# A change to a kernel

A Trainium2 kernel in raw Bass. Each change is traced through the code before it is run; then its result is given, and at the end why.

## The inputs

From the reference program:

~~~python
D_MODEL = 1024
BATCH = 1
SEQ = 256
DEPTH = 2
CTX_LEN = 256
GRID_W = 64
N_HEADS = 8
HEAD_DIM = 64
ATT_W = N_HEADS * HEAD_DIM
WIN_ROWS = 8
WIN_COLS = 16
HY_W = 512
HY_ORDER = 2
HY_SHORT = 3
HY_EMB = 33
HY_BANDS = (HY_EMB - 1) // 2
HY_FILT = 64
HY_DECAY_TARGET = 1e-2
HY_FAST_PCT = 0.3
HY_SLOW_PCT = 1.5
HY_MAX_DECAY = math.log(HY_DECAY_TARGET) / HY_FAST_PCT
HY_MIN_DECAY = math.log(HY_DECAY_TARGET) / HY_SLOW_PCT
HY_DECAY_SHIFT = 0.05
PROJ_W = 3 * ATT_W + 3 * HY_W + 2 * D_MODEL
D_FF = 2816
N_EXPERTS = 8
TOP_K = 2
N_DENSE = (DEPTH + 1) // 2
N_MOE = DEPTH // 2
N_MOD = 6
EPS = 1e-6
kernel_name = "hybrid_na_hyena_moe_dit_block"
_drawn_inputs = setup_inputs
def setup_inputs(seed: int = 0) -> dict:
    key = jax.random.key(seed)
    ks = jax.random.split(key, 32)
    f32 = jnp.float32
    def nrm(k, shape, s):
        return s * jax.random.normal(k, shape, f32)
    D = D_MODEL
    return {
        'x': nrm(ks[0], (BATCH, SEQ, D), 1.0),
        'c': nrm(ks[1], (BATCH, D), 1.0),
        'ctx': nrm(ks[2], (BATCH, CTX_LEN, D), 1.0),
        'c_ctx': nrm(ks[3], (D,), 1.0),
        'w_mod': nrm(ks[4], (DEPTH, D, N_MOD * D), 0.5 * D ** -0.5),
        'b_mod': nrm(ks[5], (DEPTH, N_MOD * D), 0.02),
        'norm1_g': 1.0 + nrm(ks[6], (DEPTH, D), 0.02),
        'norm2_g': 1.0 + nrm(ks[7], (DEPTH, D), 0.02),
        'w_in': nrm(ks[8], (DEPTH, D, PROJ_W), D ** -0.5),
        'rpb': nrm(ks[9], (DEPTH, N_HEADS, 2 * WIN_ROWS - 1, 2 * WIN_COLS - 1), 0.1),
        'hy_conv_w': nrm(ks[10], (DEPTH, HY_SHORT, 3 * HY_W), HY_SHORT ** -0.5),
        'hy_conv_b': nrm(ks[11], (DEPTH, 3 * HY_W), 0.02),
        'hy_w1': nrm(ks[12], (DEPTH, HY_EMB, HY_FILT), HY_EMB ** -0.5),
        'hy_b1': nrm(ks[13], (DEPTH, HY_FILT), 0.1),
        'hy_w2': nrm(ks[14], (DEPTH, HY_FILT, HY_FILT), HY_FILT ** -0.5),
        'hy_b2': nrm(ks[15], (DEPTH, HY_FILT), 0.1),
        'hy_w3': nrm(ks[16], (DEPTH, HY_FILT, HY_ORDER * HY_W), 0.05 * HY_FILT ** -0.5),
        'hy_freq': 1.0 + nrm(ks[17], (DEPTH, 2, HY_FILT), 0.02),
        'hy_bias': nrm(ks[18], (DEPTH, HY_ORDER, HY_W), 0.5),
        'w_pa': nrm(ks[19], (DEPTH, ATT_W, D), ATT_W ** -0.5),
        'w_pb': nrm(ks[20], (DEPTH, HY_W, D), HY_W ** -0.5),
        'w_o': nrm(ks[21], (DEPTH, D, D), D ** -0.5),
        'ffn_w1': nrm(ks[22], (N_DENSE, D, D_FF), D ** -0.5),
        'ffn_w3': nrm(ks[23], (N_DENSE, D, D_FF), D ** -0.5),
        'ffn_w2': nrm(ks[24], (N_DENSE, D_FF, D), D_FF ** -0.5),
        'moe_router': nrm(ks[25], (N_MOE, D, N_EXPERTS), D ** -0.5),
        'moe_w1': nrm(ks[26], (N_MOE, N_EXPERTS, D, D_FF), D ** -0.5),
        'moe_w3': nrm(ks[27], (N_MOE, N_EXPERTS, D, D_FF), D ** -0.5),
        'moe_w2': nrm(ks[28], (N_MOE, N_EXPERTS, D_FF, D), D_FF ** -0.5),
        'final_g': 1.0 + nrm(ks[29], (D,), 0.02),
    }
def setup_inputs(seed=0):
    import zlib
    import numpy as np
    out = dict(_drawn_inputs(seed))
    spreads = {}
    factors = {'norm1_g': 6.966,
     'norm2_g': 15.917,
     'rpb': 48.185,
     'hy_conv_b': 8.0,
     'hy_b1': 3.435,
     'hy_b2': 2.899,
     'hy_freq': 8.0,
     'final_g': 8.87}
    for name, (base, spread) in spreads.items():
        noise = np.random.default_rng([zlib.crc32(name.encode()), seed]).standard_normal(out[name].shape)
        drawn = base * np.exp(spread * noise) if base else spread * noise
        out[name] = __import__('jax').numpy.asarray(drawn.astype(out[name].dtype))
    for name, factor in factors.items():
        out[name] = (out[name] * factor).astype(out[name].dtype)
    return out
~~~

## The kernel

This version passes the check below. Parts that the changes do not touch are left out, as marked.

~~~python
import math
from contextlib import ExitStack
import numpy as np
import concourse.bass as bass
from concourse import mybir
F32 = mybir.dt.float32
R32 = mybir.dt.float32r
U32 = mybir.dt.uint32
ALU = mybir.AluOpType
ACT = mybir.ActivationFunctionType
AX = mybir.AxisListType.X
P = 128
D = 1024
DK = D // P
L = 256
TOK = 2 * L
PROJ = 5120
ATT_W, HY_W = 512, 512
OFF_U, OFF_GA, OFF_GB = 1536, 3072, 4096
HEADS, HD = 8, 64
GRID, WIN = 64, 16
RPB_R, RPB_C = 15, 31
FF = 2816
FK = FF // P
NE = 8
BLK = 256
NB = FF // BLK
NFFT = 384
BINS = 96
# ... lines 30 to 41 left out
MOD_U, U_U, QKV_U, MERGE_U, WO_U, UP_U, DOWN_U = 24, 6, 6, 12, 4, 22, 16
MRING = 4
MCH = 48
MTRIPS = MOD_U // MRING
MODB, MTB = 4, 5
SHIFT1, SCALE1, GATE1, SHIFT2, SCALE2, GATE2 = range(6)
# ... lines 48 to 54 left out
    base, n = [{}, {}], 0
# ... lines 56 to 59 left out
        for name, count in stages:
# ... lines 61 to 63 left out
def build(nc, t, out):
    base, n_units = unit_bases()
    top = ExitStack()
    with top:
        def sem(name):
            return top.enter_context(nc.semaphore(name))
        def sb(stack, name, shape, dt=F32):
            return stack.enter_context(nc.sbuf_tensor(name, shape, dt))
        X = sb(top, "x_residual", [P, DK, TOK])
        small = sb(top, "small_inputs", [P, N_SMALL])
        def part_of(name, spec=None, **sizes):
# ... lines 75 to 78 left out
        ident = part_of("ident")
        flip = part_of("flip")
        bmod = part_of("b_mod")
        g1 = part_of("norm1_g", "p (l k) -> p l k", l=2)
# ... lines 83 to 91 left out
        mod = sb(top, "modulation", [P, 2 * MCH, 2])
        na1 = sb(top, "norm1_scale", [P, DK, 2])
        na2 = sb(top, "norm2_scale", [P, DK, 2])
        rs = sb(top, "rms", [P, TOK])
        mrow = rs[:, 0:BLK]
        sq = sb(top, "squares", [P, 2, TOK])
        act1 = sb(top, "filter_act", [P, L])
        PS = top.enter_context(nc.psum_tensor("psum", [P, 8, 512], F32))
        st = ExitStack()
        raw = sb(st, "raw_units", [P, 2, 2048])
        WH = sb(st, "units_hi", [P, 2, 2048], R32)
        WL = sb(st, "units_lo", [P, 2, 2048], R32)
        m1 = ExitStack()
        mring = sb(m1, "mod_units", [P, MRING, 2048])
        m1.close()
        HH = sb(st, "h_hi", [P, DK, TOK], R32)
        HL = sb(st, "h_lo", [P, DK, TOK], R32)
        def place(name, kb, shape, dt=F32):
            with ExitStack() as here:
                if kb:
                    sb(here, "gap_" + name, [P, int(kb * 256)])
                return sb(here, name, shape, dt)
        spec = place("filter_spectra", 0, [BINS, 2, 5, HY_W])
        dftf = place("dft_forward", 20, [P, 2, 4 * BINS])
        dfti = place("dft_inverse", 23, [BINS, 4, L])
        UV = place("hyena_v", 27, [P, 4, TOK])
        UX = [place("hyena_x1", 35, [P, 4, TOK]), place("hyena_x2", 43, [P, 4, TOK])]
        mlp = place("filter_mlp", 35, [P, N_MLP])
        arg = place("sine_argument", 37, [P, 2, L])
# ... lines 121 to 130 stand in the diff
        VT = place("tokens_major", 51, [P, 2, HY_W])
        Y = place("product_spectrum", 59, [BINS, 4, HY_W])
        pt = place("product_terms", 75, [BINS, 2, HY_W])
# ... lines 134 to 138 left out
        bias = place("att_bias", 59, [P, HEADS, 6 * GRID])
        mask = place("att_mask", 71, [P, 6 * GRID])
        S = place("scores", 73, [P, 2, TOK])
# ... lines 142 to 152 left out
        MDH = place("mid_hi", 0, [P, FK, TOK], R32)
        MDL = place("mid_lo", 44, [P, FK, TOK], R32)
# ... lines 155 to 166 left out
        mo_h = sb(mt, "moe_h", [P, DK, L])
# ... lines 168 to 190 left out
        tri = sb(mo, "before", [P, P])
# ... lines 192 to 194 left out
        x_in = sem("x_in")
        mlp_in, tap_in, dft_in = sem("mlp_in"), sem("tap_in"), sem("dft_in")
# ... lines 197 to 200 left out
        unit_done = sem("unit_done")
        evac = sem("evac")
        dve_chain = sem("dve_chain")
# ... lines 204 to 209 stand in the diff
        setup_done = sem("setup_done")
        f_pe, f_po, f_ac, f_dv = (sem("f_" + s) for s in ("pe", "po", "ac", "dv"))
        n_sq, n_pe, n_rt = sem("n_sq"), sem("n_pe"), sem("n_rt")
        n_t, n_hi, n_lo = sem("n_t"), sem("n_hi"), sem("n_lo")
# ... lines 214 to 217 left out
        a_on, a_ot, a_hi, a_lo = (sem("a_" + s) for s in ("on", "ot", "hi", "lo"))
        a_flip, a_bias = sem("a_flip"), sem("a_bias")
        m_sig, m_sum, m_hi, m_lo = (sem("m_" + s) for s in ("sig", "sum", "hi", "lo"))
        up_silu, up_mid, up_hi, up_lo = (sem("up_" + s) for s in ("silu", "mid", "hi", "lo"))
# ... lines 222 to 233 left out
        def mslot(l, i, n):
            if l or i == 0:
                return mring[:, n, :]
            if n < MRING - 1:
                return mslots[n][:]
            return mslot1[:] if i == 1 else mslot2[:]
        evb, n = [{}, {}], 0
# ... lines 241 to 246 left out
        norm_c0 = [0, 0, 0, L, L]
        items_before = [0, 16, 32, 48, 56]
        block = top.enter_context(nc.Block())
        @block.sync
        def _(sp):
            def load(u, s, dst, src):
                sp.dma_start(dst, src).then_inc(raw_in[s], 16)
            def free(u):
                if not isinstance(u, int) or u >= 2:
                    sp.wait_ge(lo_done, u - 1)
            def unit(w, u):
# ... lines 258 to 281 stand in the diff
                    with sp.Fori(0, U_U // 2) as i:
                        for s in range(2):
                            free(b["u"] + 2 * i + s)
                            load(0, s, raw[:, s, :], unit(t["w_in"][l], 2 * i + (OFF_U // BLK + s)))
# ... lines 286 to 299 left out
                if l == 0:
                    with sp.Fori(0, NB) as i:
                        for s, w in enumerate(("ffn_w1", "ffn_w3")):
                            free(b["up"] + 2 * i + s)
                            load(0, s, raw[:, s, :], unit(t[w], i))
                    def down_loads(i):
# ... lines 306 to 321 stand in the diff
                with sp.Fori(0, NE) as e:
                    E0 = g * NE + e
                    for j, (kind, b) in enumerate(ORDER):
                        sp.wait_ge(e_lo, NU + NU * E0 + slot_before(j, RAW) + 1)
                        src = unit((t["moe_w1"], t["moe_w3"], t["moe_w2"])[kind], e * NB + b)
                        sp.dma_start(eraw[:, j % RAW, :], src).then_inc(e_in[j % RAW], 16)
            experts(0)
            sp.wait_ge(flag_ready, 1)
            with sp.If(sp.value_load(overi[0:1, 0:1], min_val=0, max_val=1) == 1):
                experts(1)
            sp.wait_ge(o_ready, DK)
            sp.dma_start(out.rearrange("(k p) t -> p k t", p=P), X[:, :, L:TOK]).then_inc(out_done, 16)
            sp.wait_ge(out_done, 16)
        @block.gpsimd
        def _(pool):
            def load(dst, src, s):
                pool.dma_start(dst, src).then_inc(s, 16)
# ... lines 339 to 352 stand in the diff
            def sine_argument(j):
                pool.wait_ge(f_ac, 2 * j + 1)
                a = arg[:, j, :]
                link(TS(a, a, mlp[:, FB_AT + 2 * j + 1:FB_AT + 2 * j + 2], None, ALU.mult))
# ... lines 357 to 363 left out
                sine_argument(j)
            for l in range(2):
                if l == 1:
# ... lines 367 to 374 stand in the diff
                rp = t["rpb"]
                for h in range(HEADS):
                    for half in range(2):
                        first = ((l * HEADS + h) * RPB_R + 5 - half) * RPB_C + WIN - GRID
                        src = bass.AP(rp.tensor, first, [[1, GRID], [RPB_C, 6], [1, GRID]])
                        load(bias[half * GRID:(half + 1) * GRID, h, :].rearrange("p (r c) -> p r c", r=6), src, bias_in)
            pool.wait_ge(unit_done, n_units)
# ... lines 382 to 384 left out
        def _(act):
            A = nc.scalar.activation
            def hi(u, s, half):
                act.wait_ge(raw_in[s], 16 * half + 16)
                if not isinstance(u, int) or u >= 2:
                    act.wait_ge(unit_done, u - 1)
                A(WH[:, s, :], raw[:, s, :], ACT.Copy).then_inc(hi_done, 1)
            def ahead(b, n, s):
                u = b + n + 2
                half = (u - s) // 2 if isinstance(u, int) else None
                hi(u, s, half)
# ... lines 396 to 439 stand in the diff
            att_n = att_q = 0
            for l in range(2):
# ... lines 442 to 454 stand in the diff
                    act.wait_ge(unit_done, b["u"] + n + 1)
                    for j in range(2):
                        m = 2 * n + j
                        A((UV, *UX)[m // 4][:, m % 4, c0:TOK], PS[:, 2 * (n % 2) + j, c0:TOK], ACT.Identity,
                          bias=cb[:, l, m:m + 1], scale=cw[:, l, 1, m:m + 1]).then_inc(c_ac, 1)
# ... lines 460 to 495 left out
                mb = 4 * l
                if l == 0:
                    act.nop().then_inc(m_sig, 1)
                with act.Fori(0, 2) as i:
                    for n in range(6):
                        pair, kind = n // 3, n % 3
                        ahead_loop(b["merge"], i, 6, n)
                        act.wait_ge(unit_done, b["merge"] + 6 * i + n + 1)
                        if kind < 2:
                            act.wait_ge(m_lo, mb + 2 * i + pair + 1)
                            dst = sga if kind == 0 else sgb
                            A(dst[:, :, c0:TOK], PS[:, 2 * kind:2 * kind + 2, c0:TOK], ACT.Sigmoid).then_inc(m_sig, 1)
# ... lines 508 to 517 stand in the diff
                    with act.Fori(0, NB) as i:
                        ahead_loop(b["up"], i, 2, 0)
                        act.wait_ge(unit_done, b["up"] + 2 * i + 1)
                        act.wait_ge(up_lo, i + 1)
                        A(sq[:, :, :], PS[:, 0:2, :], ACT.Silu).then_inc(up_silu, 1)
# ... lines 523 to 531 stand in the diff
                    norm_hi(3, SHIFT2, RH)
            for c in range(2):
                act.wait_ge(r_mask, c + 1)
                A(gt[:, c, 1:2], gt[:, c, 0:1], ACT.Exp).then_inc(r_ev, 1)
            for c in range(2):
                for hf in range(2):
                    act.wait_ge(h_tr, 2 * c + hf + 1)
                    A(mo_ht[:, c, hf * 512:(hf + 1) * 512], PS[:, 2 * c + hf, :], ACT.Copy).then_inc(h_ev, 1)
# ... lines 540 to 584 left out
                expert(NE - 1, True)
                act.wait_ge(sc_ev, 4 + 4 * NE * (g + 1))
            experts(0)
# ... lines 588 to 594 stand in the diff
            TT, TS, STT = V_.tensor_tensor, V_.tensor_scalar, V_.scalar_tensor_tensor
            chain = Chain(dve, dve_chain)
            link = chain.link
            def lo(u, s):
                dve.wait_ge(hi_done, u + 1)
# ... lines 600 to 606 stand in the diff
                turned = PS[:, MTB, 0:BLK].rearrange("p (j n x) -> p n j x", j=2, n=MRING)[:, :, :, 0:2]
                TT(mod[:, m, :].rearrange("p (n j) s -> p n j s", j=2), turned,
                   bmod[:, m].rearrange("p (n j) -> p n j", j=2).unsqueeze(3).to_broadcast([P, MRING, 2, 2]),
                   ALU.add).then_inc(md_out, 1)
# ... lines 611 to 622 stand in the diff
                    k, s = todo[j]
                    it = first + j
                    dve.wait_ge(n_hi, it + 1 if q < 3 else first + 2 * (j + 1))
                    dst = slice(0, L) if q == 3 else slice(s * L, (s + 1) * L)
                    STT(hl[:, k, dst], sq[:, it % 2, 0:L], mod[:, mb + k, s:s + 1],
                        hh[:, k, dst].bitcast(F32), ALU.add, ALU.subtract).then_inc(n_lo, 1)
                for j, (k, s) in enumerate(todo):
                    it = first + j
                    if j >= 2:
                        dve.wait_ge(n_lo, it - 1)
                    STT(sq[:, it % 2, 0:L], X[:, k, s * L:(s + 1) * L], scale[:, k, s:s + 1],
# ... lines 634 to 641 stand in the diff
            V_.memset(eps[:], EPS).then_inc(setup_done, 1)
            dve.sem_inc(evac, 2)
            dve.wait_ge(setup_done, 3)
            conv_items = conv_c = 0
            att_n = att_q = 0
            for l in range(2):
                b = base[l]
                c0 = 0 if l == 0 else L
                ns = 2 - l
                def decayed(l):
                    dve.wait_ge(f_pe, 11 * l + 3)
# ... lines 653 to 659 stand in the diff
                        link(STT(scale[:, :, s], mod[:, MCH * l + which * DK:MCH * l + (which + 1) * DK, s], 1.0,
# ... lines 661 to 674 stand in the diff
                    for j in range(2):
                        m = 2 * n + j
# ... lines 677 to 680 left out
                        link(STT(row[:, sl, 1:L], pv[:, sl, 0:L - 1], cw[:, l, 0, m:m + 1],
                                 row[:, sl, 1:L], ALU.mult, ALU.add))
                        last = STT(row[:, sl, 0:L - 1], pv[:, sl, 1:L], cw[:, l, 2, m:m + 1],
# ... lines 684 to 690 stand in the diff
                dve.wait_ge(evac, evb[l]["qkv"])
                for o in range(2):
                    for s in range(l, 2):
# ... lines 694 to 711 left out
                        cols = slice(s * L, (s + 1) * L)
# ... lines 713 to 771 left out
                with dve.Fori(0, 2) as i:
                    chain.enter(i, 2, 2)
                    for n in range(6):
                        pair, kind = n // 3, n % 3
                        lo(b["merge"] + 6 * i + n + 2, n % 2)
                        if kind == 2:
                            q = 4 * l + 2 * i + pair
                            dve.wait_ge(unit_done, b["merge"] + 6 * i + n + 1)
# ... lines 780 to 782 left out
                            TT(sga[:, :, c0:TOK], sga[:, :, c0:TOK], sgb[:, :, c0:TOK], ALU.add).then_inc(m_sum, 1)
                            dve.wait_ge(m_hi, q + 1)
                            mm = bass.ds(2 * (2 * i + pair), 2)
# ... lines 786 to 793 stand in the diff
                            m = 2 * n + j
                            cols = slice(s * L, (s + 1) * L)
# ... lines 796 to 801 stand in the diff
                        dve.nop().then_inc(credit, 1)
                    with dve.Fori(0, NB) as i:
                        lo(b["up"] + 2 * i + 2, 0)
                        lo(b["up"] + 2 * i + 3, 1)
                        dve.wait_ge(up_silu, i + 2)
                        dve.wait_ge(unit_done, b["up"] + 2 * i + 2)
                        TT(sq[:, :, :], sq[:, :, :], PS[:, 2:4, :], ALU.mult).then_inc(up_mid, 1)
# ... lines 809 to 832 stand in the diff
                    TT(RTL[:], router, RTH[:].bitcast(F32), ALU.subtract).then_inc(r_split, 1)
                    norm_lo(3, SHIFT2, na2, RH, RL)
            for c in range(2):
# ... lines 836 to 840 left out
                TT(gt[:, c, 0:1], tv[:, c, 1:2], tv[:, c, 0:1], ALU.subtract).then_inc(r_mask, 1)
# ... lines 842 to 932 left out
        def _(pe):
            MM, TR = nc.tensor.matmul, nc.tensor.transpose
            def mm3(o, wh, wl, xh, xl, first, last):
                MM(o, wh, xh, start=first, stop=False)
                MM(o, wh, xl, start=False, stop=False)
                return MM(o, wl, xh, start=False, stop=last)
            def ready(u):
                pe.wait_ge(lo_done, u + 1)
            def cols(s, k, j):
                a = k * BLK + j * P
                return slice(a, a + P)
            def features(s, banks, c0, xh, xl, ks=range(DK), wk=None):
                for j in range(2):
                    for n, k in enumerate(ks):
                        w = n if wk is None else wk + n
# ... lines 948 to 956 stand in the diff
                if l or i:
                    pe.wait_ge(md_row, MTRIPS * l + i)
                rows = P // MRING
# ... lines 960 to 966 stand in the diff
                            pe.wait_ge(m_in[n], 16)
                        last = MM(PS[n * rows:(n + 1) * rows, MODB, 0:BLK], svec[:, k, :],
                                  mslot(l, i, n)[:, k * BLK:(k + 1) * BLK], start=k == 0, stop=k == DK - 1)
                        if k == DK - 1:
                            last.then_inc(md_pe, 1)
            def mod_turn(l, i):
                pe.wait_ge(md_row, MTRIPS * l + i + 1)
# ... lines 974 to 1008 stand in the diff
            pos = mlp[0:33, POS_AT:POS_AT + L]
            for l in range(2):
                last = MM(PS[64 * l:64 * l + 64, 6, 0:L], mlp[0:33, FW1_AT + 64 * l:FW1_AT + 64 * l + 64], pos, start=True, stop=True)
# ... lines 1012 to 1042 stand in the diff
                for o in range(2):
                    for s in range(l, 2):
                        n = conv_items
# ... lines 1046 to 1130 left out
                with pe.Fori(0, 2) as i:
                    for n in range(6):
# ... lines 1133 to 1143 left out
                        last.then_inc(unit_done, 1)
                pe.wait_ge(m_lo, 4 * l + 5)
                for n in range(WO_U):
# ... lines 1147 to 1181 stand in the diff
                x_ = slice(c * P, (c + 1) * P)
                for k in range(DK):
                    MM(PS[:, c, 0:NE], RH[:, k, x_], RTH[:, k, :], start=k == 0, stop=False)
# ... lines 1185 to 1288 left out
        self.eng, self.sem, self.n, self.i, self.per = eng, sem, 0, None, 0
    def enter(self, i, per, trips):
        self.i, self.per, self.trips, self.start = i, per, trips, self.n
# ... lines 1292 to 1305 left out
    decay = np.exp(-dist[:, None] * rates[None, :]) + 0.05
# ... lines 1307 to 1379 left out
~~~

## The check

Each version is built for the chip and then run in the instruction-level simulator with its race detector on. The run must end, and the outputs must be finite and agree with the reference within bounds. A version can fail by a data race, a semaphore race, a deadlock, NaN or inf, wrong values, a read of memory that it has not written, or a refusal by the build. The simulator fills memory that was never written with NaN and refuses most reads of bytes that still belong to an earlier tile. The race detector takes semaphore waits and drains, with what follows from them, as order. Queue order serves between TensorE's matmuls and transposes, except in the row-tile case below; on another engine it does not order a compute instruction's write after an earlier compute instruction's read, whatever the distance. It also counts as data races, when nothing orders them, two engines on one PSUM bank and 32-partition quadrant, reads included; two matmuls from different row tiles of one tiling mode into one bank and quadrant; and two Pool instructions in which different Q7 cores both read or both write the same 16 partitions, the cores being counted from each operand's start partition. A wait on an engine's compute instruction covers its earlier compute instructions. Most reads of SBUF or PSUM bytes last written under another tensor's name are refused, padding included.

## Change 1, to the kernel above

~~~diff
--- before.py
+++ after.py
@@ -121,10 +121,15 @@
         turns = place("sine_turns", 39, [P, L])
         part = place("sine_part", 40, [P, L])
         act0 = place("filter_act0", 41, [P, L])
+        mrow0 = place("first_rows", 42, [P, BLK])
+        def mod_rows(l, i):
+            return mrow if l or i >= 2 else mrow0[:]
         decays = [place("decay0", 59, [P, 2, 2, HY_W]), place("decay1", 88, [P, 2, 2, HY_W])]
         dftks = [place("dft_filter0", 79, [P, 2, 5 * BINS]), place("dft_filter1", 96, [P, 2, 5 * BINS])]
         taps = place("filter_taps", 67, [P, 2, 2, HY_W])
+        tapss = [taps[:], decays[1][:].rearrange("p c o w -> p o c w")]
         fw3 = place("filter_w3", 75, [P, 2, HY_W])
+        fw3s = [fw3[:], mring[:, 0, 0:2 * HY_W].rearrange("p (o c) -> p o c", o=2)]
         mslots = [place("mod0_units_a", 83, [P, 2048]), place("mod0_units_b", 91, [P, 2048]),
                   place("mod0_units_c", 51, [P, 2048])]
         mslot1, mslot2 = place("mod0_units_d", 27, [P, 2048]), place("mod0_units_e", 59, [P, 2048])
@@ -204,6 +209,7 @@
         pool_chain = sem("pool_chain")
         s_ready = sem("s_ready")
         m_in = [sem(f"m_in{n_}") for n_ in range(MRING)]
+        m1_in = [sem(f"m1_in{n_}") for n_ in range(MRING)]
         m0_in = [sem(f"m0_in{n_}") for n_ in range(MRING)]
         md_pe = sem("md_pe")
         md_row, md_tr, md_out = sem("md_row"), sem("md_turn"), sem("md_out")
@@ -258,24 +264,23 @@
                 if isinstance(u, int):
                     return w[u]
                 return w[bass.ds(u, 1)].rearrange("o p c -> (o p) c")
-            def mod_load(l, i, n):
-                into = m_in if l or i == 0 else m0_in
-                sp.dma_start(mslot(l, i, n), unit(t["w_mod"][l], MRING * i + n)).then_inc(into[n], 16)
+            def mod_load(i, n):
+                into = m0_in if i else m_in
+                sp.dma_start(mslot(0, i, n), unit(t["w_mod"][0], MRING * i + n)).then_inc(into[n], 16)
             for l in range(2):
                 b = base[l]
                 if l == 0:
-                    for n in range(MRING):
-                        mod_load(0, 0, n)
+                    for i in range(2):
+                        for n in range(MRING):
+                            mod_load(i, n)
                     for s in range(2):
                         load(0, s, raw[:, s, :], unit(t["w_in"][l], OFF_U // BLK + s))
-                    for n in range(MRING):
-                        mod_load(0, 1, n)
                     for u in range(2, U_U):
                         for n in range(MRING):
                             sp.wait_ge(md_pe, MRING * (u - 1) + n + 1)
                             if u == 2 and n == MRING - 1:
                                 sp.wait_ge(f_dv, 4)
-                            mod_load(0, u, n)
+                            mod_load(u, n)
                         free(u)
                         load(0, u % 2, raw[:, u % 2, :], unit(t["w_in"][l], OFF_U // BLK + u))
                 else:
@@ -306,16 +311,8 @@
                         for s in range(2):
                             free(b["down"] + 2 * i + s)
                             load(0, s, raw[:, s, 0:11 * P], unit(t["ffn_w2"], 2 * i + s))
-                    def next_mod_loads(i):
-                        for n in range(MRING):
-                            sp.wait_ge(md_pe, MOD_U + MRING * i + n - MRING + 1)
-                            mod_load(1, i, n)
-                    down_loads(0)
-                    sp.wait_ge(unit_done, b["down"])
-                    with sp.Fori(0, MTRIPS) as i:
-                        down_loads(i + 1)
-                        next_mod_loads(i)
-                    down_loads(DK - 1)
+                    with sp.Fori(0, DK) as i:
+                        down_loads(i)
             sp.wait_ge(lo_done, n_units)
             sp.wait_ge(unit_done, n_units)
             def experts(g):
@@ -339,14 +336,12 @@
             load(mlp[:], t["mlp"], mlp_in)
             load(small[:], t["small"], consts_in)
             load(X[:], t["x_all"], x_in)
-            def tap_loads(l):
-                load(fw3[:], t["hy_w3"], tap_in)
-                if l == 0:
-                    load(decays[0][:], t["decay"], tap_in)
-                    load(dftks[0][:], t["dftk"], tap_in)
+            load(fw3s[0], t["hy_w3"], tap_in)
+            load(decays[0][:], t["decay"], tap_in)
+            load(dftks[0][:], t["dftk"], tap_in)
+            def dft_loads():
                 load(dftf[:], t["dftf"], dft_in)
                 load(dfti[:], t["dfti"], dft_in)
-            tap_loads(0)
             chain = Chain(pool, pool_chain)
             link = chain.link
             TS = nc.gpsimd.tensor_scalar
@@ -367,8 +362,16 @@
                     pool.wait_ge(evac, evb[0]["wo"] + 1)
                     load(decays[1][:], t["decay"], tap_in)
                     load(dftks[1][:], t["dftk"], tap_in)
-                    pool.wait_ge(unit_done, base[1]["u"])
-                    tap_loads(1)
+                    pool.wait_ge(unit_done, base[0]["down"])
+                    with pool.Fori(0, MTRIPS) as i:
+                        for n in range(MRING):
+                            pool.wait_ge(md_pe, MOD_U + MRING * i + n - MRING + 1)
+                            src = t["w_mod"][1][bass.ds(MRING * i + n, 1)].rearrange("o p c -> (o p) c")
+                            load(mring[:, n, :], src, m1_in[n])
+                    pool.wait_ge(md_pe, 2 * MOD_U)
+                    load(fw3s[1], t["hy_w3"], tap_in)
+                pool.wait_ge(unit_done, base[l]["u"] + 1 - l)
+                dft_loads()
                 pool.wait_ge(y_z, (4 if l == 0 else 6))
                 pool.wait_ge(y_lo, (2 if l == 0 else 3))
                 load(mask[:], t["mask"], bias_in)
@@ -396,44 +399,41 @@
             def ahead_loop(b, i, stride, n):
                 u0 = b + n + 2
                 hi(u0 + stride * i, n % 2, u0 // 2 + (stride // 2) * i)
-            def norm_roots(q):
+            def norm_square(q, k):
                 c0 = norm_c0[q]
-                if q == 0:
-                    act.wait_ge(x_in, 16)
-                elif q < 4:
-                    act.wait_ge(evac, (None, evb[0]["wo"] + WO_U, evb[0]["down"] + DK, evb[1]["wo"] + WO_U)[q])
-                for k in range(DK):
-                    if 8 * q + k >= 2:
-                        act.wait_ge(n_pe, 8 * q + k - 1)
-                    if q and k < 2:
-                        act.wait_ge(n_lo, items_before[q])
-                    A(sq[:, k % 2, c0:TOK], X[:, k, c0:TOK], ACT.Square).then_inc(n_sq, 1)
+                kreg = not isinstance(k, int)
+                if kreg or 8 * q + k >= 2:
+                    act.wait_ge(n_pe, 8 * q + k - 1)
+                slot = k % 2
+                A(sq[:, slot, c0:TOK], X[:, k, c0:TOK], ACT.Square).then_inc(n_sq, 1)
+            def norm_root(q):
+                c0 = norm_c0[q]
                 act.wait_ge(n_pe, 8 * q + 8)
                 A(rs[:, c0:TOK], PS[:, 7, c0:TOK], ACT.Sqrt, bias=eps[:, 0:1], scale=1.0 / D).then_inc(n_rt, 1)
-            def norm_hi(q, shift, hh):
+            def norm_hi(q, shift, hh, first=0, count=2 * DK):
                 mb = MCH * (q // 2) + shift * DK
                 streams = range(1 if q == 3 else 0, 2)
-                it = items_before[q]
-                for k in range(DK):
-                    for s in streams:
-                        act.wait_ge(n_t, it + 1)
-                        dst = hh[:, k, 0:L] if q == 3 else hh[:, k, s * L:(s + 1) * L]
-                        A(dst, sq[:, it % 2, 0:L], ACT.Identity,
+                todo = [(k, s) for k in range(DK) for s in streams]
+                for j in range(first, min(first + count, len(todo))):
+                    k, s = todo[j]
+                    it = items_before[q] + j
+                    act.wait_ge(n_t, it + 1)
+                    dst = hh[:, k, 0:L] if q == 3 else hh[:, k, s * L:(s + 1) * L]
+                    A(dst, sq[:, it % 2, 0:L], ACT.Identity,
+                      bias=mod[:, mb + k, s:s + 1]).then_inc(n_hi, 1)
+                    if q == 3:
+                        A(mo_h[:, k, :], sq[:, it % 2, 0:L], ACT.Identity,
                           bias=mod[:, mb + k, s:s + 1]).then_inc(n_hi, 1)
-                        if q == 3:
-                            A(mo_h[:, k, :], sq[:, it % 2, 0:L], ACT.Identity,
-                              bias=mod[:, mb + k, s:s + 1]).then_inc(n_hi, 1)
-                        it += 1
             act.wait_ge(consts_in, 16)
             act.wait_ge(setup_done, 3)
             A(svec[:, :, 0:2], cvec, ACT.Silu).then_inc(s_ready, 1)
-            def spectra_out(l):
-                for q in range(10):
-                    act.wait_ge(f_pe, 11 * l + 4 + q)
-                    A(spec[:, q // 5, q % 5, :], PS[0:BINS, q % 8, :], ACT.Copy).then_inc(f_ac, 1)
-            def filter_act(j):
+            def spectrum_out(l, q):
+                act.wait_ge(f_pe, 11 * l + 4 + q)
+                A(spec[:, q // 5, q % 5, :], PS[0:BINS, (q + 2 * l) % 8, :], ACT.Copy).then_inc(f_ac, 1)
+            def filter_arg(j):
                 act.wait_ge(f_pe, j + 1)
                 A(arg[:, j, :], PS[:, 6, 0:L], ACT.Identity, bias=mlp[:, FB_AT + 2 * j:FB_AT + 2 * j + 1]).then_inc(f_ac, 1)
+            def filter_sine(j):
                 act.wait_ge(f_po, j + 1)
                 A((act0, act1)[j][:], arg[:, j, :], ACT.Sin).then_inc(f_ac, 1)
             conv_items = 0
@@ -442,13 +442,28 @@
                 b = base[l]
                 c0 = 0 if l == 0 else L
                 if l == 0:
-                    filter_act(0)
-                    filter_act(1)
+                    filter_arg(0)
+                    filter_sine(0)
+                    filter_arg(1)
+                    act.wait_ge(x_in, 16)
+                    for k in range(DK):
+                        norm_square(0, k)
+                    norm_root(0)
+                    filter_sine(1)
                     for s in range(2):
                         hi(s, s, 0)
-                norm_roots(2 * l)
-                spectra_out(l)
-                norm_hi(2 * l, SHIFT1, HH)
+                    early = 0
+                else:
+                    for q in range(2):
+                        spectrum_out(l, q)
+                    norm_root(2)
+                    for q in range(2, 5):
+                        spectrum_out(l, q)
+                    early = 5
+                for q in range(early, 10):
+                    spectrum_out(l, q)
+                    norm_hi(2 * l, SHIFT1, HH, 2 * (q - early), 2)
+                norm_hi(2 * l, SHIFT1, HH, 2 * (10 - early))
                 for n in range(U_U):
                     u = b["u"] + n + 2
                     hi(u, n % 2, u // 2)
@@ -508,10 +523,14 @@
                         else:
                             act.wait_ge(m_sum, mb + 2 * i + pair + 2)
                             A(MH[:, bass.ds(2 * (2 * i + pair), 2), c0:TOK], sga[:, :, c0:TOK], ACT.Copy).then_inc(m_hi, 1)
+                act.wait_ge(n_lo, items_before[2 * l + 1])
                 for n in range(WO_U):
                     if l == 0 or n < 2:
                         hi(b["wo"] + n + 2, n % 2, b["wo"] // 2 + (n + 2) // 2)
-                norm_roots(2 * l + 1)
+                    act.wait_ge(evac, evb[l]["wo"] + n + 1)
+                    for k in range(2 * n, 2 * n + 2):
+                        norm_square(2 * l + 1, k)
+                norm_root(2 * l + 1)
                 if l == 0:
                     norm_hi(1, SHIFT2, HH)
                     act.nop().then_inc(up_silu, 1)
@@ -523,9 +542,13 @@
                         ahead_loop(b["up"], i, 2, 1)
                         act.wait_ge(up_mid, i + 2)
                         A(MDH[:, bass.ds(2 * i, 2), :], sq[:, :, :], ACT.Copy).then_inc(up_hi, 1)
-                    with act.Fori(0, DK) as i:
+                    act.wait_ge(up_lo, NB + 1)
+                    for m in range(DK):
                         for n in range(2):
-                            ahead_loop(b["down"], i, 2, n)
+                            u = b["down"] + 2 * m + n + 2
+                            hi(u, n, u // 2)
+                        act.wait_ge(evac, evb[0]["down"] + m + 1)
+                        norm_square(2, m)
                 else:
                     act.wait_ge(unit_done, n_units)
                     A(RTH[:], router, ACT.Copy).then_inc(r_split, 1)
@@ -588,7 +611,9 @@
             act.wait_ge(flag_ready, 1)
             with act.If(act.value_load(overi[0:1, 0:1], min_val=0, max_val=1) == 1):
                 experts(1)
-            norm_roots(4)
+            for k in range(DK):
+                norm_square(4, k)
+            norm_root(4)
         @block.vector
         def _(dve):
             V_ = nc.vector
@@ -600,7 +625,7 @@
                 TT(WL[:, s, :], raw[:, s, :], WH[:, s, :].bitcast(F32), ALU.subtract).then_inc(lo_done, 1)
             def mod_row(l, i):
                 dve.wait_ge(md_pe, MOD_U * l + MRING * i + MRING)
-                V_.tensor_copy(mrow, PS[:, MODB, 0:BLK]).then_inc(md_row, 1)
+                V_.tensor_copy(mod_rows(l, i), PS[:, MODB, 0:BLK]).then_inc(md_row, 1)
             def mod_out(l, i):
                 dve.wait_ge(md_tr, MTRIPS * l + i + 1)
                 m = bass.ds(MCH * l + 2 * MRING * i, 2 * MRING)
@@ -611,12 +636,13 @@
             def mod_both(l, i):
                 mod_row(l, i)
                 mod_out(l, i)
-            def norm_lo(q, shift, scale, hh, hl, between=None):
-                mb = MCH * (q // 2) + shift * DK
+            def norm_reciprocal(q):
                 c0 = norm_c0[q]
-                streams = range(1 if q == 3 else 0, 2)
                 dve.wait_ge(n_rt, q + 1)
                 link(V_.reciprocal(rs[:, c0:TOK], rs[:, c0:TOK]))
+            def norm_lo(q, shift, scale, hh, hl):
+                mb = MCH * (q // 2) + shift * DK
+                streams = range(1 if q == 3 else 0, 2)
                 todo = [(k, s) for k in range(DK) for s in streams]
                 first = items_before[q]
                 def low(j):
@@ -634,8 +660,6 @@
                         rs[:, s * L:(s + 1) * L], ALU.mult, ALU.mult).then_inc(n_t, 1)
                     if j:
                         low(j - 1)
-                    if between:
-                        between(j)
                 low(len(todo) - 1)
             V_.memset(ones[:], 1.0).then_inc(setup_done, 1)
             V_.memset(svec[:], 0.0).then_inc(setup_done, 1)
@@ -653,7 +677,7 @@
                     dve.wait_ge(tap_in, 16 * 3 * (l + 1))
                     for o in range(2):
                         for pc in range(2):
-                            TT(taps[:, o, pc, :], PS[:, 2 * o + pc, :], decays[l][:, pc, o, :],
+                            TT(tapss[l][:, o, pc, :], PS[:, 2 * l + 2 * o + pc, :], decays[l][:, pc, o, :],
                                ALU.mult).then_inc(f_dv, 1)
                 def norm_scale(scale, which, g):
                     for s in range(2):
@@ -661,14 +685,18 @@
                                  g[:, l, :], ALU.add, ALU.mult))
                 if l == 0:
                     dve.wait_ge(consts_in, 16)
-                    for i in range(2):
-                        mod_both(0, i)
+                    norm_reciprocal(0)
+                    mod_both(0, 0)
+                    decayed(0)
+                    mod_both(0, 1)
                     for s in range(2):
                         lo(s, s)
                     dve.wait_ge(md_out, 2)
                     dve.wait_ge(x_in, 16)
-                decayed(l)
-                norm_scale(na1, SCALE1, g1)
+                    norm_scale(na1, SCALE1, g1)
+                else:
+                    norm_scale(na1, SCALE1, g1)
+                    norm_reciprocal(2)
                 norm_lo(2 * l, SHIFT1, na1, HH, HL)
                 for n in range(U_U):
                     lo(b["u"] + n + 2, n % 2)
@@ -684,7 +712,9 @@
                                    row[:, sl, 0:L - 1], ALU.mult, ALU.add)
                     last.then_inc(evac, 1)
                     if l == 0 and n < MTRIPS - 2:
-                        mod_both(0, 2 + n)
+                        mod_row(0, 2 + n)
+                    if l == 0 and 1 <= n < MTRIPS - 1:
+                        mod_out(0, 1 + n)
                 if l == 0:
                     dve.wait_ge(md_out, MTRIPS)
                 norm_scale(na2, SCALE2, g2)
@@ -786,8 +816,6 @@
                             TT(ML[:, mm, c0:TOK], sga[:, :, c0:TOK], MH[:, mm, c0:TOK].bitcast(F32), ALU.subtract).then_inc(m_lo, 1)
                     chain.exit()
                 for n in range(WO_U):
-                    if l == 0 or n < 2:
-                        lo(b["wo"] + n + 2, n % 2)
                     dve.wait_ge(unit_done, b["wo"] + n + 1)
                     for j in range(2):
                         for s in range(l, 2):
@@ -796,6 +824,9 @@
                             last = STT(X[:, m, cols], PS[:, 2 * (n % 2) + j, cols], mod[:, MCH * l + GATE1 * DK + m, s:s + 1],
                                        X[:, m, cols], ALU.mult, ALU.add)
                     last.then_inc(evac, 1)
+                    if l == 0 or n < 2:
+                        lo(b["wo"] + n + 2, n % 2)
+                norm_reciprocal(2 * l + 1)
                 if l == 0:
                     norm_lo(1, SHIFT2, na2, HH, HL)
                     for credit in (up_mid, up_lo):
@@ -809,24 +840,21 @@
                         dve.wait_ge(up_hi, i + 1)
                         TT(MDL[:, bass.ds(2 * i, 2), :], sq[:, :, :], MDH[:, bass.ds(2 * i, 2), :].bitcast(F32),
                            ALU.subtract).then_inc(up_lo, 1)
-                    def down_pair(i, mods):
-                        for mm in range(2):
-                            for s in range(2):
-                                lo(b["down"] + 4 * i + 2 * mm + s + 2, s)
-                            if mods:
-                                mod_row(1, 2 * i + mm)
-                            dve.wait_ge(unit_done, b["down"] + 4 * i + 2 * mm + 2)
-                            for s in range(2):
-                                cols = slice(s * L, (s + 1) * L)
-                                xm = X[:, bass.ds(2 * i + mm, 1), cols].rearrange("p m t -> p (m t)")
-                                last = STT(xm, PS[:, mm, cols], mod[:, bass.ds(GATE2 * DK + 2 * i + mm, 1), s],
-                                           xm, ALU.mult, ALU.add)
-                            last.then_inc(evac, 1)
-                            if mods:
-                                mod_out(1, 2 * i + mm)
-                    with dve.Fori(0, MTRIPS // 2) as i:
-                        down_pair(i, True)
-                    down_pair(MTRIPS // 2, False)
+                    for m in range(DK):
+                        lo(b["down"] + 2 * m + 2, 0)
+                        if m < MTRIPS:
+                            mod_row(1, m)
+                        if m == DK - 1:
+                            decayed(1)
+                        dve.wait_ge(unit_done, b["down"] + 2 * m + 2)
+                        for s in range(2):
+                            cols = slice(s * L, (s + 1) * L)
+                            last = STT(X[:, m, cols], PS[:, m % 2, cols], mod[:, GATE2 * DK + m, s:s + 1],
+                                       X[:, m, cols], ALU.mult, ALU.add)
+                        last.then_inc(evac, 1)
+                        lo(b["down"] + 2 * m + 3, 1)
+                        if m < MTRIPS:
+                            mod_out(1, m)
                     dve.wait_ge(md_out, 2 * MTRIPS)
                 else:
                     dve.wait_ge(r_split, 1)
@@ -948,9 +976,9 @@
                         last = mm3(PS[:, banks + j, c0:TOK], WH[:, s, cols(s, w, j)], WL[:, s, cols(s, w, j)],
                                    xh[:, k, c0:TOK], xl[:, k, c0:TOK], n == 0, n == len(ks) - 1)
                 return last
-            def norm_sums(q):
+            def norm_sums(q, ks=range(DK)):
                 c0 = norm_c0[q]
-                for k in range(DK):
+                for k in ks:
                     pe.wait_ge(n_sq, 8 * q + k + 1)
                     MM(PS[:, 7, c0:TOK], ones[:], sq[:, k % 2, c0:TOK], start=k == 0, stop=k == DK - 1).then_inc(n_pe, 1)
             def mod_units(l, i):
@@ -960,7 +988,7 @@
                 for k in range(DK):
                     for n in range(MRING):
                         if k == 0 and l:
-                            pe.wait_ge(m_in[n], 16 * (i + 2))
+                            pe.wait_ge(m1_in[n], 16 * (i + 1))
                         elif k == 0 and i:
                             pe.wait_ge(m0_in[n], 16 * i)
                         elif k == 0:
@@ -974,35 +1002,53 @@
                 if l or i:
                     pe.wait_ge(md_out, MTRIPS * l + i)
                 for j in range(2):
-                    last = TR(PS[:, MTB, j * P:(j + 1) * P], mrow[:, j * P:(j + 1) * P], ident)
+                    last = TR(PS[:, MTB, j * P:(j + 1) * P], mod_rows(l, i)[:, j * P:(j + 1) * P], ident)
                 last.then_inc(md_tr, 1)
+            def streamed(q, c0):
+                per = (items_before[q + 1] - items_before[q]) // DK
+                for k in range(DK):
+                    pe.wait_ge(n_lo, items_before[q] + per * (k + 1))
+                    for j in range(2):
+                        last = mm3(PS[:, j, c0:TOK], WH[:, 0, cols(0, k, j)], WL[:, 0, cols(0, k, j)],
+                                   HH[:, k, c0:TOK], HL[:, k, c0:TOK], k == 0, k == DK - 1)
+                return last
             def hyena_inputs(l):
                 for n in range(U_U):
                     ready(base[l]["u"] + n)
                     if n >= 2 or l:
                         pe.wait_ge(evac, evb[l]["u"] + n - 1)
-                    features(n % 2, 2 * (n % 2), L * l, HH, HL).then_inc(unit_done, 1)
+                    if n == 0:
+                        streamed(2 * l, L * l).then_inc(unit_done, 1)
+                    else:
+                        features(n % 2, 2 * (n % 2), L * l, HH, HL).then_inc(unit_done, 1)
+                    if l == 0 and 1 <= n < MTRIPS - 1:
+                        mod_turn(0, 1 + n)
                     if l == 0 and n < MTRIPS - 2:
                         mod_units(0, 2 + n)
-                        mod_turn(0, 2 + n)
                 pe.wait_ge(evac, evb[l]["qkv"])
             def filter_taps(l):
                 pe.wait_ge(tap_in, 16 * 3 * (l + 1))
                 r = slice(64 * l, 64 * l + 64)
                 for o in range(2):
                     for pc in range(2):
-                        last = MM(PS[:, 2 * o + pc, :], act1[r, pc * P:(pc + 1) * P], fw3[r, o, :],
+                        last = MM(PS[:, 2 * l + 2 * o + pc, :], act1[r, pc * P:(pc + 1) * P], fw3s[l][r, o, :],
                                   start=True, stop=True)
                 last.then_inc(f_pe, 1)
             def filter_spectra(l):
                 pe.wait_ge(f_dv, 4 * l + 4)
-                pe.wait_ge(n_rt, 2 * l + 1)
                 for q in range(10):
+                    bank = (q + 2 * l) % 8
+                    if l and q == 2:
+                        norm_sums(2, [DK - 1])
+                    if bank == 7:
+                        pe.wait_ge(n_rt, 2 * l + 1)
+                    if l and q == 6:
+                        pe.wait_ge(evac, evb[0]["down"] + DK)
                     if q >= 8:
                         pe.wait_ge(f_ac, 10 * l + 5 + q - 8)
                     o, g = q // 5, q % 5
                     for c in range(2):
-                        last = MM(PS[0:BINS, q % 8, :], dftks[l][:, c, g * BINS:(g + 1) * BINS], taps[:, o, c, :],
+                        last = MM(PS[0:BINS, bank, :], dftks[l][:, c, g * BINS:(g + 1) * BINS], tapss[l][:, o, c, :],
                                   start=c == 0, stop=c == 1)
                     last.then_inc(f_pe, 1)
             pe.wait_ge(mlp_in, 16)
@@ -1012,31 +1058,25 @@
             last.then_inc(f_pe, 1)
             pe.wait_ge(setup_done, 3)
             pe.wait_ge(s_ready, 1)
-            mod_units(0, 0)
             pe.wait_ge(f_ac, 2)
             for l in range(2):
                 r = slice(64 * l, 64 * l + 64)
                 last = MM(PS[r, 6, 0:L], mlp[r, FW2_AT:FW2_AT + 64], act0[r, :], start=True, stop=True)
             last.then_inc(f_pe, 1)
+            norm_sums(0)
+            mod_units(0, 0)
             mod_turn(0, 0)
+            pe.wait_ge(f_ac, 4)
+            filter_taps(0)
             mod_units(0, 1)
             mod_turn(0, 1)
-            pe.wait_ge(f_ac, 4)
             conv_items = 0
             att_n = att_q = 0
             for l in range(2):
                 b = base[l]
                 c0 = 0 if l == 0 else L
-                if l == 1:
-                    pe.wait_ge(md_out, 2 * MTRIPS)
-                    pe.wait_ge(evac, evb[0]["down"] + DK)
-                    norm_sums(2)
-                filter_taps(l)
-                if l == 0:
-                    norm_sums(0)
-                    pe.wait_ge(md_out, 2)
+                pe.wait_ge(md_out, MTRIPS * 2 if l else 2)
                 filter_spectra(l)
-                pe.wait_ge(n_lo, items_before[2 * l] + 16)
                 pe.wait_ge(f_ac, 10 * l + 14)
                 hyena_inputs(l)
                 pe.wait_ge(dft_in, 16 * 2 * (l + 1))
@@ -1147,35 +1187,43 @@
                     ready(b["wo"] + n)
                     pe.wait_ge(evac, evb[l]["wo"] + n - 1)
                     features(n % 2, 2 * (n % 2), c0, MH, ML).then_inc(unit_done, 1)
-                norm_sums(2 * l + 1)
+                    if n:
+                        norm_sums(2 * l + 1, (2 * n - 2, 2 * n - 1))
+                norm_sums(2 * l + 1, (DK - 2, DK - 1))
                 if l == 0:
-                    pe.wait_ge(n_lo, items_before[1] + 16)
-                    with pe.Fori(0, NB) as i:
+                    ready(b["up"])
+                    pe.wait_ge(evac, evb[0]["wo"] + WO_U)
+                    streamed(1, 0).then_inc(unit_done, 1)
+                    def up_second(i):
+                        ready(b["up"] + 2 * i + 1)
+                        pe.wait_ge(up_mid, i + 1)
+                        features(1, 2, 0, HH, HL).then_inc(unit_done, 1)
+                    up_second(0)
+                    with pe.Fori(1, NB) as i:
                         ready(b["up"] + 2 * i)
                         pe.wait_ge(up_silu, i + 1)
                         features(0, 0, 0, HH, HL).then_inc(unit_done, 1)
-                        ready(b["up"] + 2 * i + 1)
-                        pe.wait_ge(up_mid, i + 1)
-                        features(1, 2, 0, HH, HL).then_inc(unit_done, 1)
+                        up_second(i)
                     pe.wait_ge(up_lo, NB + 1)
-                    def down_pair(i, mods):
-                        for mm in range(2):
-                            pe.wait_ge(evac, evb[l]["down"] + 2 * i + mm - 1)
-                            for s in range(2):
-                                ready(b["down"] + 4 * i + 2 * mm + s)
-                                for n in range(11):
-                                    w = slice(n * P, (n + 1) * P)
-                                    k = 11 * s + n
-                                    last = mm3(PS[:, mm, :], WH[:, s, w], WL[:, s, w], MDH[:, k, :], MDL[:, k, :],
-                                               k == 0, k == FK - 1)
-                                last.then_inc(unit_done, 1)
-                                if s == 0 and mods:
-                                    mod_units(1, 2 * i + mm)
-                            if mods:
-                                mod_turn(1, 2 * i + mm)
-                    with pe.Fori(0, MTRIPS // 2) as i:
-                        down_pair(i, True)
-                    down_pair(MTRIPS // 2, False)
+                    for m in range(DK):
+                        pe.wait_ge(evac, evb[l]["down"] + m - 1)
+                        for s in range(2):
+                            ready(b["down"] + 2 * m + s)
+                            for n in range(11):
+                                w = slice(n * P, (n + 1) * P)
+                                k = 11 * s + n
+                                last = mm3(PS[:, m % 2, :], WH[:, s, w], WL[:, s, w], MDH[:, k, :], MDL[:, k, :],
+                                           k == 0, k == FK - 1)
+                            last.then_inc(unit_done, 1)
+                            if s == 0 and m:
+                                norm_sums(2, [m - 1])
+                            if s == 0 and m < MTRIPS:
+                                mod_units(1, m)
+                        if m < MTRIPS:
+                            mod_turn(1, m)
+                        if m == DK - 2:
+                            pe.wait_ge(md_out, 2 * MTRIPS)
+                            filter_taps(1)
             pe.wait_ge(n_lo, 56)
             pe.wait_ge(r_split, 2)
             for c in range(2):
~~~

### Trace

1. Hunks in order.
 - Placement: adds `mrow0` (1 KiB at 42 KiB), `mod_rows`, `tapss` (layer 1 in `decays[1]`), `fw3s` (layer 1 in `mring` slot 0).
 - Semaphores: adds `m1_in[4]`.
 - SP: layer-0 modulation trips 0 and 1 load first; layer-1 modulation loads leave SP, and down loads become a plain loop.
 - Pool: takes the layer-1 modulation loads, the `fw3s[1]` load and later `dft_loads`.
 - ACT: splits `norm_roots` into `norm_square`/`norm_root`, interleaves `spectrum_out` with `norm_hi`, and puts squares inside wo and down.
 - DVE: splits out `norm_reciprocal`, delays `mod_out`, moves wo `lo` after evac, unrolls down and places `decayed(1)` at m=7.
 - PE: `streamed`, split `norm_sums`, early `filter_taps(1)`, rotated spectra banks `(q+2*l)%8`.

2. Does `mrow0` overlap live bytes? `act0` is 256 fp32 at 41, so it ends at 42; `mrow0` covers 42–43. `UX[0]` covers 35–43, written by ACT only after `unit_done` of hyena units. PE reads `mrow0` in `mod_turn(0,0)` and `(0,1)`, earlier on PE, so that wait covers them. `mod_row(0,1)` overwrites `mrow0` after `mod_out(0,0)` waited `md_tr` 1. No conflict.

3. Startup, as a possible deadlock.
 - PE: f_pe 1, `f_ac` 2, f_pe 2, `norm_sums(0)`, modulation 0, `f_ac` 4, taps (f_pe 3), modulation 1.
 - ACT: arg 0 (f_ac 1), sine 0 (2), arg 1 after f_pe 2 (3), squares, root, sine 1 (4).
 - Pool waits f_ac 1 and 3.
 - DVE: `n_rt` 1, `mod_both(0,0)`, `decayed(0)` on f_pe 3, `mod_both(0,1)`.

 PE's `mod_turn(0,0)` needs `md_row` 1, which needs root 0, which needs `n_pe` 8, issued before it. Each wait points backwards.

4. SP trips 0 and 1. Trip 1 fills 83, 91, 51 and 27 KiB; `dftk0` ends at 82.75. Trip 2 slot 3 goes to 59–67, over `decays[0]`, behind `sp.wait_ge(f_dv, 4)`. From trip 2 on, trip u slot n waits `md_pe` 4(u-1)+n+1, the matmul that last read that slot, except for trip 2 slot 3, which goes to a new place. Trip 5 needs 17..20, from `mod_units(0,4)` at PE n=2. Clear.

5. Delayed `mod_out`: does `mod_row(0,3)` overwrite `mrow` before `mod_turn(0,2)` has read it? DVE n=1 waits `md_pe` 16, from `mod_units(0,3)`, which PE issues after `mod_turn(0,2)`; a wait on an engine's compute instruction covers its earlier compute instructions. MTB: `mod_turn(0,3)` waits `md_out` 3, given by `mod_out(0,2)` at DVE n=1. Turns run for n=1..4 (2..5), rows n=0..3, outs n=1..4; counts match. `mrow` shares `rs`: `mod_row(0,2)` follows `low(15)`, whose `n_hi` wait follows the last `n_t`, so the `rs` reads are complete.

6. ACT slices of `norm_hi`. Layer 0: first = 0,2,..,14, then 16 and 18 empty, final call first=20 empty. Layer 1: q=5..9 give items 0..9, the final call starts at 10. All 16 items appear once. `streamed` waits `n_lo` base+2(k+1), per = 2 for q 0, 1 and 2; it ends at the full count.

7. Removed wait: `n_lo` and `evac` waits of `norm_roots`. In wo, `act.wait_ge(n_lo, items_before[2l+1])` stays ahead of the squares, and `evac` n+1 precedes squares 2n and 2n+1. For q=2, `up_lo` NB+1 frees `sq`. For q=4 the `n_lo` 56 wait is gone. Can ACT overwrite `sq` early? It waits `r_mask` from DVE, issued after `norm_lo(3)`, which itself waits `n_hi`. Ordered before the expert phase, whose lines are left out in part.

8. Wo loop order. ACT n: `hi(wo+n+2)` on `unit_done` wo+n+1; DVE n: evac, then `lo`. PE n=1 reads unit wo+1, already split in merge, then sums 0 and 1, whose squares need evac wo+1. PE n=2 needs `lo(wo+2)` from DVE n=0. No circle. Bank 7: PE's `n_sq` wait covers earlier ACT reads and its `m_lo` wait earlier DVE ones.

9. `mring` in layer 1. `HH` and `HL` (16 KiB each) take the 32 KiB that `mring` gave up. Pool waits `unit_done` base[0]["down"], so every up matmul on `HH` and `HL` is complete. Slot n trip i waits `md_pe` 24+4i+n-3: trip 0 gives 21..24, trip 5 gives 41..44. PE waits `m1_in[n]` 16(i+1), one load in flight per semaphore. `fw3s[1]` follows `md_pe` 48; `tap_in` reaches 96. Later `HH` writes by ACT wait f_pe 15, after `filter_taps(1)` on PE; `HL` writes follow through `n_hi`.

10. Down loop.
 - m=0: PE s=0, modulation, s=1, turn; DVE `lo(b+2)`, row, `unit_done` b+2, evac, `lo(b+3)`, out; ACT hi b+2, b+3, evac 1, square 0.
 - m=1: PE s=0, sum 0 on `n_sq` 17, available.
 - m=2: ACT needs `n_pe` 17, from PE m=1.
 - m=6: PE waits `md_out` 12, supplied by DVE m=5, then runs taps.
 - m=7: DVE `decayed(1)` waits f_pe 14 (2+1+10+1), then evac.

 ACT's last hi is b+17, loaded by SP's layer-1 loop. SP `free` waits `lo_done` u-1. No cycle.

11. PSUM in layer 1. Taps use banks 2..5: 2 and 3 were read by DVE in up, 4 and 5 by row/out, all before `md_out` 12. Spectra banks are 2,3,4,5,6,7,0,1,2,3. `f_dv` 8 frees 2–5, `n_rt` 3 frees 7, evac down+8 precedes q=6 and 7, `f_ac` 15 and 16 free 2 and 3. `norm_root(2)` needs `n_pe` 24, issued at PE q=2, and ACT needs only f_pe 15 and 16 before it. The Trainium skill warns that two engines in one bank and quadrant collide, reads included; while DVE reads 2–5 at m=7, PE writes 1 and 7.

12. Names and bytes. `tapss[1]` is `decays[1]` (88–96) in place, same element in and out, read under that name; `MDL` ends at 88. `spec` over `MDH` is written after f_pe 15, behind all down matmuls. `dftf` and `dfti` (20–27) over `MDH` wait `unit_done` base[1]["u"]. In layer 0 `dft_in` still reaches 32 before PE waits.

13. DVE hazards. X m=7 evac then the `norm_lo(2)` read: `n_rt` 3 follows ACT's evac wait. `norm_reciprocal` is called for q 0,1,2,3, each before its `norm_lo`. The q=4 reciprocal would be in left-out lines.

14. Weighing. No printed line gives a failure. The riskiest access is `fw3s[1]` and the Pool loads in bytes shared with `HH`; `pool.wait_ge(unit_done, base[0]["down"])`, `md_pe` 48 and ACT's f_pe wait close it. What remains uncertain is left-out code. The forecast is a pass.

Verdict before the run: it passes the check (chance of passing: 82 in 100).

### Result

The version passed the check. It also gave the right result on a Trainium2 chip.

## Why change 1 passed

A near version failed with a data race:

~~~text
PsumBankConflict: PSUM bank conflict (core 0): PE WRITE(psum) and the earlier DVE READ(psum) both use PSUM bank 5, partitions 0-31, and nothing orders them: the earlier instruction is DVE instruction #431 and engine PE is only synchronized with DVE instructions through #430.
Prior Instruction I-3886 : DVE TensorTensor wait:S[md_turn]>=12 out=[dt.float32@modulation_set+176:[[192, 128], [1, 16]]] in=[dt.float32@psum_set+2560:[[4096, 128], [32, 4], [128, 2], [1, 2]], dt.float32@small_inputs_set+360:[[584, 128], [1, 8], [0, 2]]] op=AluOpType.add  update:S[md_out]++1
[cut]
~~~

From that version to this one:

~~~diff
--- before.py
+++ after.py
@@ -122,4 +122,7 @@
         part = place("sine_part", 40, [P, L])
         act0 = place("filter_act0", 41, [P, L])
+        mrow0 = place("first_rows", 42, [P, BLK])
+        def mod_rows(l, i):
+            return mrow if l or i >= 2 else mrow0[:]
         decays = [place("decay0", 59, [P, 2, 2, HY_W]), place("decay1", 88, [P, 2, 2, HY_W])]
         dftks = [place("dft_filter0", 79, [P, 2, 5 * BINS]), place("dft_filter1", 96, [P, 2, 5 * BINS])]
@@ -623,5 +626,5 @@
             def mod_row(l, i):
                 dve.wait_ge(md_pe, MOD_U * l + MRING * i + MRING)
-                V_.tensor_copy(mrow, PS[:, MODB, 0:BLK]).then_inc(md_row, 1)
+                V_.tensor_copy(mod_rows(l, i), PS[:, MODB, 0:BLK]).then_inc(md_row, 1)
             def mod_out(l, i):
                 dve.wait_ge(md_tr, MTRIPS * l + i + 1)
@@ -1000,5 +1003,5 @@
                     pe.wait_ge(md_out, MTRIPS * l + i)
                 for j in range(2):
-                    last = TR(PS[:, MTB, j * P:(j + 1) * P], mrow[:, j * P:(j + 1) * P], ident)
+                    last = TR(PS[:, MTB, j * P:(j + 1) * P], mod_rows(l, i)[:, j * P:(j + 1) * P], ident)
                 last.then_inc(md_tr, 1)
             def streamed(q, c0):
@@ -1220,4 +1223,5 @@
                             mod_turn(1, m)
                         if m == DK - 2:
+                            pe.wait_ge(md_out, 2 * MTRIPS)
                             filter_taps(1)
             pe.wait_ge(n_lo, 56)
~~~

The easiest place to break is `filter_taps(1)`, now inside the down loop at m=6. It writes banks `2 * l + 2 * o + pc` = 2, 3, 4, 5. Bank 5 is `MTB`, which DVE's `mod_out(1, 5)` reads. `pe.wait_ge(md_out, 2 * MTRIPS)` makes PE wait for 12, the count that this read completes.

The near version lacks that line. Its message names a DVE read waiting for `S[md_turn]>=12` and incrementing `md_out`: `mod_out(1, 5)`, instruction #431. PE was ordered only through #430, most likely `lo(b["down"] + 2 * m + 3, 1)` at m=5, which DVE issues just before and which `ready` at m=6 waits for. The PE write is likely the tap matmul with o=1, pc=1. The deciding rule, a bank conflict between two engines on one bank and quadrant with nothing ordering them, comes from the message; the Trainium skill's PSUM page says the hardware raises an error there.

The other near difference is separate. `norm_reciprocal(0)` now precedes `mod_both(0, 0)`, and `mrow` is `rs[:, 0:BLK]`, so without `mrow0` trips 0 and 1 would overwrite reciprocals that `norm_lo` still needs. That effect was not run in isolation.

The trace in hindsight. The forecast was right. Step 11 decided it: taps use banks 2 to 5, "all before `md_out` 12", which is the wait that the near version lacks. Step 10 supplies that count from DVE m=5. 

There are two gaps. Step 14 calls `fw3s[1]` and the Pool loads the riskiest access, while the near run broke at bank 5. Steps 2 and 5 never ask why trips 0 and 1 leave `mrow`: in `rs` they would overwrite reciprocal 0.

Step 7's remark on the expert phase and step 13's remark on the reciprocal for q=4 rest on left-out lines; the pass settles both for the simulator, and the chip run gave the right result.

To carry over. When PE work moves earlier into a loop, list the PSUM banks it writes and find, for each, the wait covering the other engine's last read; a wait on the instruction just before that read does not cover it. When a producer moves ahead of a user of aliased scratch, check which live values that scratch overwrites.
